# A change to a kernel

A Trainium2 kernel in raw Bass. Each change is traced through the code before it is run; then its result is given, and at the end why.

## The inputs

From the reference program:

~~~python
D_MODEL = 2048
BATCH = 1
SEQ = 256
DEPTH = 2
D_MIX = D_MODEL
GROUP = D_MIX // 4
MLA_HEADS = 4
MLA_NOPE = 128
MLA_ROPE = 64
MLA_V = GROUP // MLA_HEADS
MLA_QK = MLA_NOPE + MLA_ROPE
Q_LORA = 512
KV_LORA = 256
ROPE_BASE = 10000.0
ATT_BLOCK = 128
SC_WIDTH = GROUP
SC_K = 3
CF_WIDTH = GROUP
CF_K = 31
RET_HEADS = 4
RET_DV = GROUP // RET_HEADS
RET_DK = RET_DV // 2
RET_CHUNK = 128
D_FF = 5632
FFN_K = 3
PLE_DIM = 256
EPS = 1e-6
IN_SIZES = (Q_LORA, KV_LORA, MLA_ROPE,
            SC_WIDTH, SC_WIDTH, SC_WIDTH,
            CF_WIDTH, CF_WIDTH,
            RET_HEADS * RET_DK, RET_HEADS * RET_DK,
            RET_HEADS * RET_DV, RET_HEADS * RET_DV)
N_IN = sum(IN_SIZES)
F32 = jnp.float32
D_MIX_2 = D_MODEL
N_GROUPS = 4
GROUP_W = D_MIX_2 // N_GROUPS
HEAD_DIM = 128
N_HEADS = GROUP_W // HEAD_DIM
DIFF_QK_DIM = HEAD_DIM // 2
MOBA_BLOCK = 256
MOBA_TOPK = 3
MOBA_Q_CHUNK = 64
GLA_DK = HEAD_DIM // 2
GLA_DV = HEAD_DIM
GLA_RANK = 16
GLA_TAU = 16.0
Q_BLOCK = 128
def setup_inputs(seed=0):
    out = dict(first_inputs(seed))
    for name, value in second_inputs(seed + 1).items():
        if name != "x":
            out[name + "_2"] = value
    return out
def setup_inputs(seed=0):
    import zlib
    import numpy as np
    out = dict(_drawn_inputs(seed))
    spreads = {}
    factors = {'g_qa': 8.0,
     'g_kva': 8.0,
     'g_qn': 8.0,
     'g_kn': 8.0,
     'g_cf_ln': 5.729,
     'b_cf_ln': 6.252,
     'g_ret': 6.941,
     'g_ffn': 2.857,
     'g_pe': 8.0,
     'norm_g_2': 4.63,
     'fox_fb_2': 64.0,
     'diff_lam_2': 6.033,
     'diff_norm_g_2': 8.0,
     'gla_ba_2': 5.877,
     'gla_norm_g_2': 8.0,
     'final_norm_g_2': 7.635}
    for name, (base, spread) in spreads.items():
        noise = np.random.default_rng([zlib.crc32(name.encode()), seed]).standard_normal(out[name].shape)
        drawn = base * np.exp(spread * noise) if base else spread * noise
        out[name] = jnp.asarray(drawn.astype(out[name].dtype))
    for name, factor in factors.items():
        out[name] = (out[name] * factor).astype(out[name].dtype)
    return out
~~~

## The kernel

This version passes the check below. Parts that the changes do not touch are left out, as marked.

~~~python
from contextlib import ExitStack
import numpy as np
import concourse.bass as bass
from concourse import mybir
F32 = mybir.dt.float32
F32R = mybir.dt.float32r
I32 = mybir.dt.int32
ALU = mybir.AluOpType
ACT = mybir.ActivationFunctionType
AX = mybir.AxisListType.X
P = 128
T = 256
GROUP = 512
D = 2048
DC = D // P
L = 2
F = 5632
FC = F // P
NG = 4
# ... lines 20 to 25 stand in the diff
PI = float(np.pi)
LEVELS = (128, 64, 32, 16, 8, 4, 2, 1)
FINE = (16, 8, 4, 2, 1, 0)
A_ZQ, A_ZKV, A_ZKR, A_SCB, A_SCC, A_SCH, A_CFA, A_CFG, A_RQ, A_RK, A_RV, A_RG = (
    0, 512, 768, 832, 1344, 1856, 2368, 2880, 3392, 3648, 3904, 4416)
B_FQ, B_FF, B_FG, B_DQ, B_MQ, B_GQ, B_GA, B_GG = 0, 1536, 1540, 2052, 4100, 6148, 7172, 7188
def rotation(half, group):
    m = np.zeros((P, P), np.float32)
    for base in range(0, P, group):
        for i in range(half):
            m[base + half + i, base + i] = -1.0
            m[base + i, base + half + i] = 1.0
    return m
def rope_rows(rot, group):
    inv = (np.float32(500000.0) ** (-np.arange(0, rot, 2, dtype=np.float32) / np.float32(rot))).astype(np.float32)
    ang = (np.arange(T, dtype=np.float32)[:, None] * inv[None, :]).astype(np.float32)
    cos, sin = np.ones((P, T), np.float32), np.zeros((P, T), np.float32)
    for base in range(0, P, group):
        for i in range(rot):
# ... lines 45 to 87 left out
VECTORS = (("g_mix", 16), ("g_qa", 4), ("g_kva", 2), ("g_qn", 2), ("g_kn", 2), ("w_sc", 12), ("w_cf", 124),
           ("b_cf", 4), ("g_cf_ln", 4), ("b_cf_ln", 4), ("g_ret", 4), ("g_ffn", 16), ("w_ffn_conv", 264),
           ("g_pe", 16), ("norm_g_2", 16), ("fox_fb_2", 1), ("diff_norm_g_2", 1), ("gla_ba_2", 2),
           ("gla_norm_g_2", 1), ("final_norm_g_2", 16))
def vector_places():
    at, places, n = {}, [], 0
    for name, per in VECTORS:
        for l in range(1 if name == "final_norm_g_2" else L):
            at[name, l] = n
            places.append((name, l, per, n))
# ... lines 98 to 100 left out
def packed_vectors(inputs):
    packed = np.zeros((P, VECTOR_COLUMNS), np.float32)
    for name, l, per, at in vector_places()[1]:
        v = inputs[name] if name == "final_norm_g_2" else inputs[name][l]
        if name in ("w_sc", "w_cf", "w_ffn_conv"):
# ... lines 106 to 116 left out
def slab_table():
    table = []
    def add(key, name, l, kt, m, count, cols, k0=0):
        table.append((key, name, l, kt, m, count, cols[:count], k0))
    for l in range(L):
# ... lines 122 to 124 left out
        add(("cfa", l), "w_in", l, DC, P, 4, straight(A_CFA))
# ... lines 126 to 150 left out
def streams_both(key):
    return key[0] in ("zq", "zkr", "cfg", "cfa", "wo", "up", "down", "pg", "wout", "gla", "misc", "fox", "diff", "moba", "gates")
# ... lines 153 to 164 left out
    rows = w[k0 * P:(k0 + kt) * P].reshape(kt, P, -1)
    return np.stack([rows[:, :, c:c + m].transpose(1, 0, 2).reshape(P, kt * m) for c in cols])
class Run:
    def __init__(self, slabs, kt, m, count, src, loop, first):
        self.slabs, self.kt, self.m, self.count, self.src, self.loop = slabs, kt, m, count, src, loop
        self.first = first
        self.head = self.tail = 0
def build(nc, d, out):
    with ExitStack() as ctx:
        _build(nc, d, out, ctx)
    return nc
def _build(nc, d, out, ctx):
    def sb(name, shape, dt=F32):
        return ctx.enter_context(nc.sbuf_tensor(name, shape, dt))
    x = sb("x", [P, DC, T])
    H = sb("H", [P, DC, 2 * T], F32R)
    area_raw = nc.sbuf_tensor("raw", [P, RAW, 2048], F32)
    raw = area_raw.__enter__()
    area_raw.__exit__(None, None, None)
    wlo = sb("wlo", [P, RAW, 2048], F32R)
    whi = sb("whi", [P, RAW, 2048], F32R)
    cst = sb("cst", [P, CONST_W])
    cols = sb("cols", [P, VECTOR_COLUMNS])
    ones = sb("ones", [P, P])
    eps = sb("eps", [P, 1])
    eps_q = sb("eps_q", [P, 1])
    inv_q = sb("inv_q", [P, 8])
    g_qk = sb("g_qk", [P, L])
    trig = sb("trig", [P, 4, T])
    neglam = sb("neglam", [P, L])
    lamv = sb("lamv", [P, 8])
    wa2 = trig[0:16, 0:L, :]
    pT_hl = sb("pT_hl", [P, L, 2, 2 * T], F32R)
    sqacc = sb("sqacc", [P, T])
    sqtmp = sb("sqtmp", [P, T])
    rms = sb("rms", [P, T])
    act_f = sqtmp
    rstd = sb("rstd", [P, 2 * T])
    tmp = sb("tmp", [P, 4, T])
    soft = sb("soft", [P, 2, 384])
    stat = sb("stat", [P, 16])
    counted = sb("unused", [P, 3])
    inv_rms = sb("inv_rms", [P, 8])
    zeros = sb("zeros", [1, 384], mybir.dt.bfloat16)
    probT = sb("probT", [P, 384])
    vtok = sb("vtok", [P, T])
    w4 = sb("w4", [P, 4, T])
    small = sb("small", [P, T])
    small2 = sb("small2", [P, T])
# ... lines 214 to 231 left out
    def S(name):
        if name not in sems:
            sems[name] = ctx.enter_context(nc.semaphore(name))
        return sems[name]
# ... lines 236 to 239 left out
    def col(name, l, k=0):
        at = col_at[name, l] + k
        return cols[:, at:at + 1]
    HANDED = ("wo", "pg", "wout", "rg", "gates")
    runs, by, h_free = [], {}, {}
    sources = {"qn": cq, "qr": cq, "kv": cq[:, 4:6, :]}
    for key, _, _, kt, m, count, _, _ in slab_table():
# ... lines 247 to 252 left out
        by[key] = Run(d[slab_name(key)], kt, m, count, src, loop, sum(r.count for r in runs))
# ... lines 254 to 259 left out
        runs.append(by[key])
    def run_of(n):
        for r in runs:
            if r.first <= n < r.first + r.count:
                return r
        return None
    def groups(eng, r, tail):
        full = (r.count - max(tail, r.tail)) // 4 if r.loop else 0
        for k in range(4 * r.head):
            yield k // 4, k % 4
        if full >= 2:
            with eng.Fori(r.head, full) as i:
                for j in range(4):
                    yield i, j
        else:
            full = r.head
        for k in range(4 * full, r.count):
            yield k // 4, k % 4
    def at_run(r, i, j, ahead=0):
        return run_of(r.first + 4 * i + j + ahead) if isinstance(i, int) else r
    Y_ORDER = [list(range(DC)),
               [0, 1, 2, 3, 4, 5, 6, 7, 8, 9, 12, 13, 14, 15, 10, 11]]
# ... lines 282 to 287 stand in the diff
    MOBA_ROPES = (0, 4, 2, 6)
    decays = tmp[:, 2:4, :]
    fox_at = slice(32, 32 + 2 * HEADS)
    fox_f, fox_ln, fox_cum = sqacc[fox_at, :], sqtmp[fox_at, :], rstd[fox_at, :]
    fox_keys = z[fox_at, 0:HEADS, :]
    SWAP_8 = list(range(8, 16)) + list(range(8)) + list(range(16, 32))
    SWAP_16 = list(range(16, 32)) + list(range(16))
    def following(l):
        return ("g_mix", 1) if l == 0 else ("norm_g_2", 0)
    def advance(beside, stages=2):
        for _ in range(stages if beside is not None else 0):
            next(beside, None)
    def finish(beside):
        for _ in beside:
            pass
    block = ctx.enter_context(nc.Block())
    @block.sync
    def _(sp):
        sp.dma_start(raw[:, 0, :], runs[0].slabs[0]).then_inc(S("raw0"), 16)
# ... lines 307 to 325 left out
    def _(pool):
# ... lines 327 to 332 left out
        done = {"sq": 0, "add": 0, "norm": 0, "g": 0, "tap": 0}
        def square_sum(final, chunks=DC):
            done["norm"] += 1
            pool.wait_ge(S("norm_sum"), done["norm"])
            if done["g"]:
                pool.wait_ge(S("g_ready"), 1 + done["g"])
            if done["tap"]:
                pool.wait_ge(S("cf_pool"), done["tap"])
            for c in range(chunks):
                pool.wait_ge(*final(c))
                if c > 1:
                    pool.wait_ge(S("pool_add"), done["add"])
                pool.tensor_tensor((sqtmp if c else sqacc)[:], x[:, c, :], x[:, c, :],
                                   ALU.mult).then_inc(S("pool_sq"), 1)
                done["sq"] += 1
                if c:
                    pool.wait_ge(S("pool_sq"), done["sq"])
                    ins = pool.tensor_tensor(sqacc[:], sqacc[:], sqtmp[:], ALU.add)
                    if c < chunks - 1:
                        ins.then_inc(S("pool_add"), 1)
                        done["add"] += 1
                    else:
                        ins.then_inc(S("square_sum"), 1)
        def slab_of(key):
            return lambda c: (S("evac"), by[key].first + c + 1)
        def activations(l, g):
            r = by["up", l, g]
            base = (l * NG + g) * GC
            pool.wait_ge(S("square_sum"), done["norm"])
            for i, j in groups(pool, r, 2):
                if j % 2 == 0:
                    continue
                pair = 2 * i + j // 2
                pool.wait_ge(S("evac"), r.first + 4 * i + j + 1)
                pool.wait_ge(S("gate_silu"), 1 + base + pair + 1)
                pool.wait_ge(S("g_ready"), 1 + base + pair)
                pool.tensor_tensor(act_f[:], tmp[:, 3, :], tmp[:, 2, :], ALU.mult).then_inc(S("act_f32"), 1)
                pool.wait_ge(S("g_hi"), base + pair + 1)
                gg = G[:, g % 2, bass.ds(pair, 1), :].rearrange("p a t -> p (a t)")
                pool.tensor_tensor(gg[:, T:2 * T], act_f[:], gg[:, 0:T].bitcast(F32),
# ... lines 373 to 392 stand in the diff
            done["g"] += NG * GC
            square_sum(slab_of(("down", l, NG - 1)))
            square_sum(lambda c: (S("gated"), DC * l + c + 1))
        for l in range(L):
            for c in range(2):
                for i in range(4):
                    n = 8 * l + 4 * c + i
                    pool.wait_ge(S("level_exp"), n + 1)
                    if n:
                        pool.wait_ge(S("level_done"), n)
                    for u in range(2):
                        pool.tensor_tensor(w4[:, 2 * u, :], z[:, 2 + c, :], decays[:, u, :], ALU.mult)
                        ins = pool.tensor_tensor(w4[:, 2 * u + 1, :], z[:, c, :], decays[:, u, :], ALU.mult)
                    ins.then_inc(S("level_ready"), 1)
            pool.wait_ge(S("tables_in"), 32)
            for k, (key, chunk, cos) in enumerate([(("diff", l), c, "cos_diff") for c in DIFF_ROPES]
                                                  + [(("moba", l), c, "cos_moba") for c in MOBA_ROPES]):
                pool.wait_ge(S("evac"), by[key].first + chunk - CHUNK[key[0]] + 2)
                if 8 * l + k:
                    pool.wait_ge(S("rope_pair"), 8 * l + k)
                both = C(cos).rearrange("p (a t) -> p a t", a=1).to_broadcast([P, 2, T])
                pool.tensor_tensor(decays, z[:, chunk:chunk + 2, :], both, ALU.mult).then_inc(S("rope_cos"), 1)
            square_sum(slab_of(("wout", l)), DC if l == 0 else DC - 1)
    @block.tensor
    def _(pe):
        cnt = {}
        def nth(name):
            cnt[name] = cnt.get(name, 0) + 1
            return cnt[name]
        def run(key, operand=None, beside=None, base=None, free=None, order=None):
            r = by[key]
            for i, j in groups(pe, r, 0):
# ... lines 425 to 431 left out
                for at in range(r.kt):
                    k = at if order is None else order[at]
                    if at == r.kt * 6 // 8:
                        advance(beside, 1)
# ... lines 436 to 450 left out
                advance(beside, 1)
# ... lines 452 to 473 left out
        def norm_sum():
            k = nth("norm")
# ... lines 476 to 481 left out
            pe.wait_ge(S("square_sum"), k - 1)
            pe.matmul(pX[:, 0:T], ones[:], sqacc[:], start=True, stop=True).then_inc(S("norm_sum"), 1)
        def norm_beside(late=0):
            for _ in range(1 + late):
                yield
            norm_sum()
            yield
        def gate_norm(l):
            yield
            pe.wait_ge(S("evac"), by["pe", l].first + 2)
            norm_sum()
            yield
# ... lines 494 to 524 left out
        def spread(places):
            pe.wait_ge(S("inverted"), nth("spread"))
            for dst, c in places:
                last = pe.matmul(dst, inv_rms[:, c:c + 1].to_broadcast([P, P]), C("ident"),
# ... lines 529 to 535 left out
                          skip_group_check=True)
                for h in range(HEADS):
                    last = pe.matmul(pX[:, 4 * t + h:4 * t + h + 1], w4[:, h, tok], ones[:, 0:1], start=False,
                                     stop=True, skip_group_check=True)
            last.then_inc(S("key_sums"), 1)
        def query_sums(l):
            pe.wait_ge(S("query_sq"), 2 * (l + 1))
            for t in range(2):
                tok = slice(t * P, (t + 1) * P)
                for p in range(2):
                    pe.matmul(pT[:, 4 * t + 2 * p:4 * t + 2 * p + 2], rstd[:, p * T + t * P:p * T + (t + 1) * P],
                              C("halves"), start=True, stop=False, skip_group_check=True)
                    for h in (2 * p, 2 * p + 1):
                        last = pe.matmul(pT[:, 4 * t + h:4 * t + h + 1], w4[:, h, tok], ones[:, 0:1], start=False,
                                         stop=True, skip_group_check=True)
            last.then_inc(S("query_sums"), 1)
        def turn_halves(lhs, srcs, to):
            for o, src in enumerate(srcs):
                last = pe.matmul(to[:, o * T:(o + 1) * T], lhs, src, start=True, stop=True, skip_group_check=True)
# ... lines 555 to 561 stand in the diff
        def channel_squares(l):
            pe.wait_ge(S("cf_sq"), l + 1)
            for t in range(2):
                for c in range(4):
                    last = pe.matmul(pX[:, t:t + 1], z[:, 16 + c, t * P:(t + 1) * P], ones[:, 0:1], start=c == 0,
                                     stop=c == 3, skip_group_check=True)
            last.then_inc(S("cf_sums"), 1)
        def ret_scores(l, h):
            half = slice(64 * (h % 2), 64 * (h % 2) + 64)
            rk, rq = z[half, 18 + h // 2, :], z[half, 16 + h // 2, :]
            pe.wait_ge(S("rope_done"), 2 * (l + 1))
            if h:
                pe.wait_ge(S("probT"), 8 * l + 4 + h)
            pe.matmul(pT[:, 0:T], rk[:, 0:P], rq, start=True, stop=False, skip_group_check=True)
            pe.matmul(pT[:, T:384], rk[:, P:T], rq[:, P:T], start=False, stop=True,
                      skip_group_check=True).then_inc(S("ret_scores"), 1)
        def scores(pairs, wait):
            k = nth("scores")
            pe.wait_ge(*wait)
# ... lines 581 to 608 left out
        def weighted(chunk, values):
# ... lines 610 to 612 left out
            if nth("weighted") > 1:
                pe.wait_ge(S("o_taken"), cnt["weighted"] - 1)
# ... lines 615 to 672 left out
        def o_spread(half):
            pe.wait_ge(S("o_inv"), cnt["o_sums"])
            if nth("o_spread") > 1:
                pe.wait_ge(S("o_normed"), cnt["o_spread"] - 1)
            for c in range(4):
                last = pe.matmul(pX[:, c * P:(c + 1) * P], inv_rms[:, 4 * half + c:4 * half + c + 1].to_broadcast([P, P]),
# ... lines 679 to 685 left out
        def behind_first(l, s):
# ... lines 687 to 728 left out
            if s in (25, 26):
                pe.wait_ge(S("evac"), by["ret", l].first + 6 + 2 * (s - 25))
                pe.wait_ge(S("masked"), cnt["scores"])
# ... lines 732 to 758 left out
        def after_slab(l, s):
# ... lines 760 to 785 left out
            if 30 <= s < 38:
# ... lines 787 to 789 left out
                scores([(z[half, 20 + h, :], z[half, 24 + h, :])], (S("masked"), cnt["scores"]))
# ... lines 791 to 843 left out
            run(("gla", l), h_ready(hbase), norm_beside(), 0)
            for key, base in MIXED[1:]:
                run((key, l), None, None, base)
            hbase += DC
            run(("wout", l), y_ready(hbase, 1), order=Y_ORDER[1])
            hbase += DC
        pe.wait_ge(S("square_sum"), nth("norm") - 1)
        for t in range(2):
            pe.matmul((pS, pT)[t][:, 0:1], sqacc[:, t * P:(t + 1) * P], ones[:, 0:1], start=True, stop=False,
                      skip_group_check=True)
        pe.wait_ge(S("last_square"), 1)
        for t in range(2):
            last = pe.matmul((pS, pT)[t][:, 0:1], w4[:, 0, t * P:(t + 1) * P], ones[:, 0:1], start=False, stop=True,
                             skip_group_check=True)
        last.then_inc(S("last_sums"), 1)
        pe.wait_ge(S("last_inverse"), 1)
        for t in range(2):
            last = pe.matmul(pX[:, t * P:(t + 1) * P], inv_rms[:, t:t + 1].to_broadcast([P, P]), C("ident"),
                             start=True, stop=True, skip_group_check=True)
# ... lines 863 to 869 stand in the diff
        def link(ins):
            k = nth("link")
            ins.then_inc(S("act_order"), 1)
            act.wait_ge(S("act_order"), k)
        def split_hi(r, i, j, ahead):
            rr = at_run(r, i, j, ahead)
            if rr is None:
                return
            n = r.first + j + ahead
            if ahead and isinstance(i, int) and n + 4 * i == AHEAD:
                return
            w = rr.kt * rr.m
            act.wait_ge(S(f"raw{n % RAW}"), 16 * (n // RAW + 1 + i))
            act.activation(whi[:, n % RAW, 0:w], raw[:, n % RAW, 0:w], ACT.Copy).then_inc(S("hi_ready"), 1)
        def run(key, beside=None, base=None, last=None):
            r = by[key]
            for i, j in groups(act, r, AHEAD):
                if not (isinstance(i, int) and r.first + j + 4 * i == 0):
                    act.wait_ge(S("slab_done"), r.first + j + 4 * i)
                handing = last is not None and isinstance(i, int) and 4 * i + j == r.count - 1
                if handing:
                    last(0, 12)
                    yield i, j
# ... lines 893 to 898 left out
                yield i, j
                advance(beside)
            act.wait_ge(S("slab_done"), r.first + r.count)
        def root(dst, src, mean):
            act.activation(dst, src, ACT.Sqrt, scale=mean, bias=eps[:]).then_inc(S("root"), 1)
        def norm():
            act.wait_ge(S("norm_sum"), nth("norm"))
            act.activation(rms[:], pX[:, 0:T], ACT.Sqrt, scale=1.0 / D, bias=eps[:]).then_inc(S("rms"), 1)
        def h_hi(src, name, base):
            for c in range(DC):
                if name:
                    act.wait_ge(S(name), base + c + 1)
                act.activation(H[:, c, 0:T], src(c), ACT.Copy).then_inc(S("h_hi"), 1)
        def x_hi(g, l, name, base, lo=0, hi=DC, handed=None):
            for c in range(lo, hi):
# ... lines 914 to 918 left out
                act.activation(H[:, c, 0:T], x[:, c, :], ACT.Copy, scale=col(g, l, c)).then_inc(S("h_hi"), 1)
        def exp_rows(unit):
            k = nth("exp")
            act.wait_ge(S("row_max"), k)
            for b, (lo, hi) in enumerate(((0, P), (P, 384))):
                last = act.activation(soft[:, unit, lo:hi], soft[:, unit, lo:hi], ACT.Exp,
                                      bias=stat[:, 4 * unit + b:4 * unit + b + 1],
                                      accum_out=stat[:, 4 * unit + 2 + b:4 * unit + 3 + b])
            last.then_inc(S("exp"), 1)
        def take_values(chunk, frm):
            act.wait_ge(S("values_turned"), nth("values"))
            act.activation(z[:, chunk:chunk + 2, :].rearrange("p a t -> p (a t)"), frm[:], ACT.Copy).then_inc(S("values"), 1)
        def take_head_probs():
            act.wait_ge(S("probs_turned"), nth("take"))
            act.wait_ge(S("head_pv"), nth("v") - 1)
            act.activation(probT[:], pT[:, 0:384], ACT.Copy).then_inc(S("probT"), 1)
        def take_o(dst):
            act.wait_ge(S("head_pv"), cnt["v"])
            act.activation(dst, pO[:, 0:T], ACT.Copy).then_inc(S("o_taken"), 1)
        def squares(dst, src, name, wait):
# ... lines 939 to 944 stand in the diff
            if s == 6:
                act.wait_ge(S("lora_sums"), l + 1)
                for g, width in ((0, 512), (2, 256)):
                    last = act.activation(inv_rms[:, g:g + 2], pX[:, g:g + 2], ACT.Sqrt, scale=1.0 / width, bias=eps[:])
                last.then_inc(S("root"), 1)
            if s == 12 and l == 0:
                set_up()
            if 7 <= s < 11:
                act.wait_ge(S("evac"), by["cfg", l].first + s - 6)
                act.activation(z[:, 8 + s - 7, :], z[:, 8 + s - 7, :], ACT.Sigmoid).then_inc(S("cf_gate"), 1)
            if s == 8:
                act.wait_ge(S("lora_f32"), l + 1)
                act.activation(cq[:, :, 0:T], z[:, 0:6, :], ACT.Copy).then_inc(S("cq_hi"), 1)
            if s == 9:
                squares(z[:, 6, :], small[:], "rope_key_sq", (S("evac"), by["zkr", l].first + 1))
            if s == 15:
                act.wait_ge(S("unit_taken"), 4 * l + 2)
                squares(w4[:], z[:, 8:12, :], "key_sq", (S("rope_key_sq"), l + 1))
            if s == 16:
# ... lines 964 to 966 left out
                act.activation(inv_rms[:], pX[:, 0:8], ACT.Sqrt, scale=1.0 / 192, bias=eps[:]).then_inc(S("root"), 1)
# ... lines 968 to 971 left out
            if s == 18:
                act.wait_ge(S("query_sums"), l + 1)
                act.activation(inv_q[:], pT[:, 0:8], ACT.Sqrt, bias=eps_q[:]).then_inc(S("query_root"), 1)
# ... lines 975 to 991 left out
            if s == 38:
                act.wait_ge(S("cf_sums"), l + 1)
                act.activation(inv_rms[:, 0:2], pX[:, 0:2], ACT.Sqrt, scale=1.0 / 512, bias=eps[:]).then_inc(S("root"), 1)
            if s == 40:
                for c in range(4):
                    act.wait_ge(S("cf_scaled"), 4 * l + c + 1)
                    act.activation(y[:, 8 + c, :], z[:, 24 + c, :], ACT.Silu,
                                   bias=col("b_cf_ln", l, c)).then_inc(S("cf_y"), 1)
            if 38 <= s:
                act.wait_ge(S("evac"), by["rg", l].first + s - 37)
                act.activation(z[:, 12 + s - 38, :], z[:, 12 + s - 38, :], ACT.Silu).then_inc(S("silu"), 1)
            if s == 40:
                act.wait_ge(S("evac"), by["sc", l].first + 12)
                act.wait_ge(S("cf_y"), 4 * (l + 1))
                for c in range(12):
                    act.wait_ge(S("h_free"), h_free["rg", l] + c // 4 + 1)
                    act.activation(H[:, c, 0:T], y[:, c, :], ACT.Copy).then_inc(S("h_hi"), 1)
            if s == 41:
                for c in range(12, 16):
# ... lines 1011 to 1016 stand in the diff
            act.wait_ge(S("lam_sums"), 4)
            act.activation(lamv[:, 4:8], lamv[:, 0:4], ACT.Exp).then_inc(S("lam_exp"), 1)
            act.wait_ge(S("p_in"), 16)
            act.activation(pT_hl[:, :, :, 0:T], z[:, 16:20, :].rearrange("p (l c) t -> p l c t", l=L),
                           ACT.Copy).then_inc(S("p_hi"), 1)
        def unit(key, pairs, chunk):
            r = by[key]
            act.wait_ge(S("slab_done"), r.first)
            act.wait_ge(S("evac"), r.first)
            for p in range(pairs):
                act.wait_ge(S("unit_out"), 4 * key[1] + (p if key[0] == "kv" else 3) + 1)
                b = bank[(by["kv", key[1]].first + p) % 4]
                act.activation(z[:, chunk + 2 * p:chunk + 2 * p + 2, :].rearrange("p a t -> p (a t)"), b[:],
                               ACT.Copy).then_inc(S("unit_taken"), 1)
        def log_sigmoids(l):
            act.wait_ge(S("decay_x"), 2 * (l + 1))
            act.wait_ge(S("fox_x"), l + 1)
            act.activation(fox_ln, fox_f, ACT.Abs)
            link(act.activation(w4[:, 0:2, :], tmp[:, 0:2, :], ACT.Abs))
            act.activation(fox_ln, fox_ln, ACT.Exp, scale=-1.0)
            link(act.activation(w4[:, 0:2, :], w4[:, 0:2, :], ACT.Exp, scale=-1.0))
            act.activation(fox_ln, fox_ln, ACT.Ln, bias=1.0).then_inc(S("fox_ln"), 1)
            act.activation(w4[:, 0:2, :], w4[:, 0:2, :], ACT.Ln, bias=1.0).then_inc(S("decay_ln"), 1)
        def level_exps(n):
            act.wait_ge(S("level_diff"), n + 1)
            link(act.activation(decays, decays, ACT.Abs))
            act.activation(decays, decays, ACT.Exp, scale=-1.0).then_inc(S("level_exp"), 1)
        def gla_mid(pair):
# ... lines 1045 to 1047 left out
            for e in range(2):
                last = act.activation(soft[:, e, P:T], (pS, pT)[e][:, P:T], ACT.Copy, scale=0.125)
            last.then_inc(S("gla_mid"), 1)
        def gla_take(l, c):
            act.wait_ge(S("gla_pv"), 2 * l + c + 1)
            for e in range(2):
                left, right = ((pS, pT), (pX, pO))[e]
                act.activation(y[:, 12 + 2 * c + e, 0:P], left[:, 384:512], ACT.Copy)
                last = act.activation(y[:, 12 + 2 * c + e, P:T], right[:, 384:512], ACT.Copy)
# ... lines 1057 to 1060 left out
        def o_root():
            act.wait_ge(S("o_sums"), nth("o_root"))
            act.activation(inv_rms[:], pX[:, 0:8], ACT.Sqrt, scale=1.0 / P, bias=eps[:]).then_inc(S("o_root"), 1)
        def silu(l, first, count, done):
            act.wait_ge(S("evac"), by["gates", l].first + done)
# ... lines 1066 to 1117 left out
        def y_split(l, k):
            act.wait_ge(S("y_gated"), 16 * l + (k + 5 if k < 10 else k - 9 if k < 14 else k + 1))
            c = Y_ORDER[1][k]
            act.activation(H[:, c, 0:T], y[:, c, :], ACT.Copy).then_inc(S("h_hi"), 1)
        def scaled_outputs(lo, hi):
            for c in range(lo, hi):
# ... lines 1124 to 1126 left out
                act.activation(z[:, c, :], x[:, c, :], ACT.Copy,
                               scale=col("final_norm_g_2", 0, c)).then_inc(S("scaled_x"), 1)
# ... lines 1129 to 1143 left out
        norm()
        for l in range(L):
# ... lines 1146 to 1154 left out
            for g in range(NG + 1):
                if g < NG:
                    base = (l * NG + g) * GC
                    for i, j in run(("up", l, g)):
                        pair = base + 2 * i + j // 2
                        if g == 0 and isinstance(i, int) and i == 0 and j == 0:
                            norm()
# ... lines 1162 to 1164 left out
                        else:
                            act.wait_ge(S("act_f32"), 1 + pair + 1)
                            act.activation(G[:, g % 2, bass.ds(2 * i + j // 2, 1), 0:T].rearrange("p a t -> p (a t)"),
                                           act_f[:], ACT.Copy).then_inc(S("g_hi"), 1)
# ... lines 1169 to 1173 left out
            for _, u in run(("pe", l)):
                for p in range(3):
                    act.wait_ge(S("pe_out"), 6 * l + 3 * u + p + 1)
                    b = aux[p] if u else bank[(by["pe", l].first + 2 + p) % 4]
                    act.activation(z[:, 8 * u + 2 * p:8 * u + 2 * p + 2, :].rearrange("p a t -> p (a t)"), b[:],
                                   ACT.Copy).then_inc(S("pe_taken"), 1)
            for i, j in run(("pg", l), last=lambda lo, hi, l=l: x_hi(*following(l), "gated", DC * l, lo, hi, ("pg", l))):
                if isinstance(i, int) and i == 0 and j == 0:
                    norm()
                act.wait_ge(S("evac"), by["pg", l].first + 4 * i + j + 1)
                act.activation(tmp[:, 1, :], tmp[:, 0, :], ACT.Sigmoid).then_inc(S("pe_gate"), 1)
            norm()
# ... lines 1186 to 1189 left out
        for l in range(L):
# ... lines 1191 to 1201 left out
            if l == 0:
                norm()
        act.wait_ge(S("last_sums"), 1)
        for t in range(2):
            last = act.activation(inv_rms[:, t:t + 1], (pS, pT)[t][:, 0:1], ACT.Sqrt, scale=1.0 / D, bias=eps[:])
        last.then_inc(S("last_root"), 1)
    @block.vector
    def _(dve):
        cnt = {}
        def nth(name):
            cnt[name] = cnt.get(name, 0) + 1
            return cnt[name]
# ... lines 1214 to 1227 left out
                              ALU.subtract).then_inc(S("lo_ready"), 1)
        def run(key, beside=None, base=None, last=None):
            r = by[key]
            for i, j in groups(dve, r, AHEAD):
                handing = last is not None and isinstance(i, int) and 4 * i + j == r.count - 1
                if handing:
                    last(0, 12)
                dve.wait_ge(S("slab_done"), r.first + j + 4 * i + 1)
                yield i, j, bank[(r.first + j) % 4]
                if handing:
                    last(12, DC)
                if base is not None:
                    (before_first if key[0] in STAGES else before_split)(key[1], base + 4 * i + j)
                split_lo(r, i, j, AHEAD)
                if base is not None:
                    (after_first if key[0] in STAGES else after_split)(key[1], base + 4 * i + j)
                advance(beside)
        def folded(dst, b, m=P):
            return dve.tensor_reduce(dst, b[0:m, :].rearrange("p (h t) -> p t h", h=2), AX, ALU.add)
        def to_z(key, chunk, m=P, scaled=True, beside=None, base=None, taps=None):
            for i, j, b in run(key, beside, base):
                advance(taps, 0 if 4 * i + j == 0 else 2)
                o = z[0:m, (chunk + 4 * i + j) % 32, :]
                if streams_both(key):
                    link(folded(o, b, m))
                    dve.tensor_tensor(o, o, rms[0:m, :], ALU.mult).then_inc(S("evac"), 1)
                elif scaled:
                    dve.tensor_tensor(o, b[0:m, 0:T], rms[0:m, :], ALU.mult).then_inc(S("evac"), 1)
                else:
                    dve.tensor_copy(o, b[0:m, 0:T]).then_inc(S("evac"), 1)
        def rooted(n=T, o=0):
            dve.wait_ge(S("root"), nth("root"))
            link(dve.reciprocal(rstd[:, o:o + n], rstd[:, o:o + n]))
        def inverse():
            dve.wait_ge(S("rms"), nth("rms"))
            link(dve.reciprocal(rms[:], rms[:]))
        def invert(columns):
            dve.wait_ge(S("root"), nth("root"))
            dve.reciprocal(inv_rms[:, 0:columns], inv_rms[:, 0:columns]).then_inc(S("inverted"), 1)
        def x_lo(g, l, lo=0, hi=DC):
            h0 = DC * ((cnt["h"] if lo else nth("h")) - 1)
            for c in range(lo, hi):
                dve.wait_ge(S("h_hi"), h0 + c + 1)
                dve.scalar_tensor_tensor(H[:, c, T:2 * T], x[:, c, :], col(g, l, c), H[:, c, 0:T].bitcast(F32),
# ... lines 1272 to 1274 left out
        def y_lo(block_, lo, hi):
            for k in range(lo, hi):
                c = Y_ORDER[block_][k]
                dve.wait_ge(S("h_hi"), DC * cnt["h"] + k + 1)
# ... lines 1279 to 1284 left out
                dve.tensor_tensor(xc, xc, b[:, T:2 * T], ALU.add).then_inc(S("evac"), 1)
            loops_end(by[key])
        def link_in_loop(ins, i, j, per=1, at=0):
            k = cnt.get("looplink", 0) + (4 * i + j) * per + at + 1
            ins.then_inc(S("dve_loop_order"), 1)
            dve.wait_ge(S("dve_loop_order"), k)
        def loops_end(r, per=1):
            cnt["looplink"] = cnt.get("looplink", 0) + r.count * per
        def mask_max(unit, scale):
            k = nth("mask")
            dve.wait_ge(S("scores"), k)
            link(dve.scalar_tensor_tensor(soft[:, unit, :], pS[:, 0:384], scale, C("causal"), ALU.mult, ALU.add),
# ... lines 1297 to 1317 left out
        def rope_two(pair, cos, sin, px):
            dve.wait_ge(S("rotated"), nth("rot"))
            turned = tmp[:, 0:2, :]
            cos, sin = (a.rearrange("p (a t) -> p a t", a=1).to_broadcast([P, 2, T]) for a in (cos, sin))
# ... lines 1322 to 1333 left out
        def cf_taps(l):
            for c in DVE_CF:
                u, o = z[:, 28 + c, :], z[:, 24 + c, :]
                link(dve.tensor_scalar(o, u, col("w_cf", l, 30 * 4 + c), col("b_cf", l, c), ALU.mult, ALU.add),
                     "cf_taps")
                yield
                for s in range(1, 31):
                    link(dve.scalar_tensor_tensor(o[:, s:T], u[:, 0:T - s], col("w_cf", l, (30 - s) * 4 + c),
                                                  o[:, s:T], ALU.mult, ALU.add), "cf_taps")
                    yield
        def lora_scaled(l):
            dve.wait_ge(S("spread"), nth("spread"))
            for c in range(6):
                ins = dve.scalar_tensor_tensor(z[:, c, :], z[:, c, :], col("g_qa", l, c) if c < 4 else col("g_kva", l, c - 4),
# ... lines 1348 to 1353 left out
        def turn_gains(l):
            dve.tensor_tensor(g_qk[:, l:l + 1], col("g_qn", l), col("g_kn", l), ALU.mult).then_inc(S("g_qk"), 1)
            dve.tensor_scalar(vtok[:, 0:P], C("rot_mla"), col("g_kn", l, 1), None, ALU.mult)
            dve.tensor_scalar(vtok[:, P:T], C("rot_mla"), col("g_qn", l, 1), None, ALU.mult).then_inc(S("turn_gains"), 1)
        def key_rope(l):
            dve.wait_ge(S("rotated"), nth("rot"))
            dve.wait_ge(S("trig"), 1)
            dve.scalar_tensor_tensor(small2[:], small[:], col("g_kn", l, 1), trig[:, 0, :], ALU.mult, ALU.mult)
# ... lines 1362 to 1374 left out
        def query_turned(l):
# ... lines 1376 to 1378 left out
            cos, sin = (trig[:, a, :].rearrange("p (a t) -> p a t", a=1).to_broadcast([P, 2, T]) for a in range(2))
            link(dve.tensor_tensor(turned, pS[:].rearrange("p (a t) -> p a t", a=2), sin, ALU.mult))
            link(dve.scalar_tensor_tensor(pair, pair, col("g_qn", l, 1), cos, ALU.mult, ALU.mult))
# ... lines 1382 to 1387 left out
        def ret_normed(l, first):
            dve.wait_ge(S("o_spread"), nth("o_spread"))
            for e in range(2):
                h = first + e
                ins = dve.scalar_tensor_tensor(y[:, 12 + h, :], y[:, 12 + h, :], col("g_ret", l, h),
# ... lines 1393 to 1409 left out
        def after_first(l, s):
            if l == 0 and 2 <= s < 12:
                advance(setting, 1)
# ... lines 1413 to 1450 left out
            if s == 39:
                dve.wait_ge(S("spread"), nth("spread"))
                for c in range(4):
                    o = z[:, 24 + c, :]
                    dve.scalar_tensor_tensor(o, o, col("g_cf_ln", l, c), pX[:, 0:T],
# ... lines 1456 to 1458 left out
        def decay_inputs(l):
            dve.wait_ge(S("decay_logits"), l + 1)
            for c in range(2):
                dve.tensor_scalar(tmp[:, c, :], pX[:, c * T:(c + 1) * T], col("gla_ba_2", l, c), None,
                                  ALU.add).then_inc(S("decay_x"), 1)
            dve.tensor_scalar(fox_f, small[fox_at, :], col("fox_fb_2", l)[fox_at], None,
# ... lines 1465 to 1489 left out
        def level_diffs(c, i, n):
            if n:
                dve.wait_ge(S("level_ready"), n)
            for u in range(2):
                half = LEVELS[2 * i + u]
                cum = (small2, small)[c][:].rearrange("p (n w) -> p n w", w=2 * half)
                ref = cum[:, :, half - 1:half].to_broadcast([P, T // (2 * half), 2 * half])
                ins = dve.tensor_tensor(decays[:, u, :].rearrange("p (n w) -> p n w", w=2 * half), cum, ref, ALU.subtract)
            ins.then_inc(S("level_diff"), 1)
        def gla_softened(pair, e):
# ... lines 1500 to 1504 left out
            sums = vtok[:, 0:64].rearrange("p (k a t) -> p k a t", k=2, a=1).to_broadcast([P, 2, 4, 32])
            where = C("block32").rearrange("p (a j t) -> p a j t", a=1, j=4).to_broadcast([P, 2, 4, 32])
# ... lines 1507 to 1523 left out
        def rope_pair(key, chunk, swap, sin):
# ... lines 1525 to 1528 left out
            both = sin.rearrange("p (a t) -> p a t", a=1).to_broadcast([P, 2, T])
            link(dve.stream_shuffle(turned, pair, swap))
            link(dve.tensor_tensor(turned, turned, both, ALU.mult))
            dve.wait_ge(S("rope_cos"), cnt["rope_cos"])
            link(dve.tensor_tensor(pair, decays, turned, ALU.add), "rope_pair")
        def gated(l, first, gate, count, scale=1.0):
            dve.wait_ge(S("silu"), nth("silu"))
            for c in range(count):
                dve.scalar_tensor_tensor(y[:, first + c, :], y[:, first + c, :], scale, z[:, gate + c, :],
# ... lines 1538 to 1563 left out
        def after_split(l, s):
# ... lines 1565 to 1576 left out
            if s in (25, 26):
                o_normed(12 + 2 * (s - 25), col("gla_norm_g_2", l))
# ... lines 1579 to 1584 left out
            if s in (42, 43):
                o_normed(4 + 2 * (s - 42), col("diff_norm_g_2", l))
# ... lines 1587 to 1598 left out
        def setup():
# ... lines 1600 to 1607 left out
            for g in range(2):
                link(dve.tensor_scalar(tmp[:, 2, :], z[:, 23, :], inv[:, g:g + 1], None, ALU.mult))
                for s, shift in ((0, 0.25), (1, 0.0)):
# ... lines 1611 to 1614 left out
                    yield
# ... lines 1616 to 1620 left out
                    yield
# ... lines 1622 to 1626 left out
            yield
# ... lines 1628 to 1647 left out
            dve.wait_ge(*((S("x_square"), n) if n else (S("x_squares"), 2)))
            dve.tensor_tensor(y[:, a:a + 4, :], y[:, a:a + 4, :], y[:, b:b + 4, :], ALU.add).then_inc(S("x_squares"), 1)
        split_lo(r0, 0, 3, 0)
        inverse()
        for l in range(L):
            for key, base in FIRST[:2]:
                if key == "zq":
                    to_z((key, l), 0, base=base)
                else:
                    for i, j, b in run((key, l), None, base):
                        link(folded(small[:], b))
                        dve.tensor_tensor(small[:], small[:], rms[:], ALU.mult).then_inc(S("evac"), 1)
            to_z(("cfg", l), 8, base=7)
            taps = cf_taps(l)
            for i, j, b in run(("cfa", l), None, 11):
                c = 4 * i + j
                dve.wait_ge(S("cf_gate"), 4 * l + c + 1)
                link(folded(z[:, 28 + c, :], b))
                link(dve.tensor_tensor(z[:, 28 + c, :], z[:, 28 + c, :], rms[:], ALU.mult))
                dve.tensor_tensor(z[:, 28 + c, :], z[:, 28 + c, :], z[:, 8 + c, :], ALU.mult).then_inc(S("evac"), 1)
                if c:
                    advance(taps, 5)
            n = by["kv", l].first
            for key, base, at, chunk in (("kv", 15, n + 3, 14), ("qn", 16, n + 1, 2), ("qr", 17, n + 2, 4)):
                for _ in run((key, l), None, base):
                    dve.tensor_copy(z[:, chunk:chunk + 2, :].rearrange("p a t -> p (a t)"),
                                    bank[at % 4][:]).then_inc(S("evac"), 1)
                    advance(taps, 3)
            to_z(("ret", l), 16, base=18, taps=taps)
            for i, j, b in run(("sc", l), None, 26):
                k = 4 * i + j
                if k == 8:
                    finish(taps)
                advance(taps, 3)
                if k < 8:
                    scaled(y[:, 4 + k, :] if k < 4 else z[:, 4 + k, :], b).then_inc(S("evac"), 1)
                else:
                    c = k - 8
                    link(scaled(tmp[:, 3, :], b))
                    u, o = z[:, 8 + c, :], tmp[:, 2, :]
                    link(dve.tensor_tensor(u, u, tmp[:, 3, :], ALU.mult))
                    link(dve.tensor_scalar(o, u, col("w_sc", l, 8 + c), None, ALU.mult))
                    for s in (1, 2):
                        link(dve.scalar_tensor_tensor(o[:, s:T], u[:, 0:T - s], col("w_sc", l, (2 - s) * 4 + c),
                                                      o[:, s:T], ALU.mult, ALU.add))
                    dve.tensor_tensor(y[:, 4 + c, :], y[:, 4 + c, :], o, ALU.mult).then_inc(S("evac"), 1)
            to_z(("rg", l), 12, base=38)
            nth("h")
            residual(("wo", l), lambda lo, hi, l=l: x_lo("g_ffn", l, lo, hi))
            for g in range(NG + 1):
                if g < NG:
                    base = (l * NG + g) * GC
                    wc = col_at["w_ffn_conv", l] + g * GC
                    for i, j, b in run(("up", l, g)):
                        pr = 2 * i + j // 2
                        s = j % 2
                        tap = [cols[:, bass.ds(wc + t * 2 * FC + s * FC + pr, 1)] for t in range(3)]
# ... lines 1705 to 1712 left out
                        link_in_loop(dve.tensor_scalar(o, f, tap[2], None, ALU.mult), i, j, 4, 2)
                        link_in_loop(dve.scalar_tensor_tensor(o[:, 1:T], f[:, 0:T - 1], tap[1], o[:, 1:T],
                                                              ALU.mult, ALU.add), i, j, 4, 3)
                        dve.scalar_tensor_tensor(o[:, 2:T], f[:, 0:T - 2], tap[0], o[:, 2:T],
# ... lines 1717 to 1723 left out
                dve.tensor_copy(z[:, 8 * j + 6:8 * j + 8, :].rearrange("p a t -> p (a t)"), b[:]).then_inc(S("evac"), 1)
# ... lines 1725 to 1730 left out
                dve.tensor_tensor(tmp[:, 0, :], tmp[:, 0, :], rms[:], ALU.mult).then_inc(S("evac"), 1)
# ... lines 1732 to 1743 left out
                        dve.tensor_tensor(small[0:64, :], small[0:64, :], rms[0:64, :], ALU.mult).then_inc(S("evac"), 1)
# ... lines 1745 to 1754 left out
        token = pX[:, 0:T].rearrange("p (a t) -> p a t", a=1).to_broadcast([P, 4, T])
# ... lines 1756 to 1777 left out
~~~

## The check

Each version is built for the chip and then run in the instruction-level simulator with its race detector on. The run must end, and the outputs must be finite and agree with the reference within bounds. A version can fail by a data race, a semaphore race, a deadlock, NaN or inf, wrong values, a read of memory that it has not written, or a refusal by the build. The simulator fills memory that was never written with NaN and refuses most reads of bytes that still belong to an earlier tile.

## Change 1, to the kernel above

~~~diff
--- before.py
+++ after.py
@@ -20,6 +20,7 @@
 GC = FC // NG
 HEADS = 4
 DVE_CF, POOL_CF = (0, 1), (2, 3)
+TAP_RING = 4
 EPS = 1e-6
 RAW = 4
 AHEAD = 3
@@ -282,6 +283,7 @@
     FIRST = (("zq", 0), ("zkr", 6), ("cfg", 7), ("cfa", 11), ("kv", 15), ("qn", 16), ("qr", 17), ("ret", 18),
              ("sc", 26), ("rg", 38))
     STAGES = [key for key, _ in FIRST]
+    product = y[:, 12:12 + TAP_RING, :]
     MIXED = (("gla", 0), ("misc", 8), ("fox", 9), ("diff", 21), ("moba", 33), ("gates", 45))
     CHUNK = {"gla": 0, "fox": 8, "diff": 20, "moba": 0, "gates": 12}
     DIFF_ROPES = (20, 24, 22, 26)
@@ -373,20 +375,17 @@
                                    ALU.subtract).then_inc(S("g_ready"), 1)
         for l in range(L):
             for c in POOL_CF:
-                pool.wait_ge(S("evac"), by["cfa", l].first + c + 1)
-                u, o = z[:, 28 + c, :], z[:, 24 + c, :]
-                if c == POOL_CF[0]:
-                    if done["norm"]:
-                        pool.wait_ge(S("square_sum"), done["norm"])
-                for s in range(31):
-                    if done["tap"]:
+                o = z[:, 24 + c, :]
+                if c == POOL_CF[0] and done["norm"]:
+                    pool.wait_ge(S("square_sum"), done["norm"])
+                for s in range(1, 31):
+                    pool.wait_ge(S("cf_product"), done["tap"] + 1)
+                    pool.wait_ge(S("cf_bias"), len(POOL_CF) * l + c - POOL_CF[0] + 1)
+                    if s > 1:
                         pool.wait_ge(S("cf_pool"), done["tap"])
+                    pool.tensor_tensor(o[:, s:T], o[:, s:T], product[:, done["tap"] % TAP_RING, s:T],
+                                       ALU.add).then_inc(S("cf_pool"), 1)
                     done["tap"] += 1
-                    w = col("w_cf", l, (30 - s) * 4 + c).to_broadcast([P, T - s])
-                    pool.tensor_tensor(sqtmp[:, s:T], u[:, 0:T - s], w, ALU.mult).then_inc(S("cf_product"), 1)
-                    pool.wait_ge(S("cf_product"), done["tap"])
-                    before = o[:, s:T] if s else col("b_cf", l, c).to_broadcast([P, T])
-                    pool.tensor_tensor(o[:, s:T], before, sqtmp[:, s:T], ALU.add).then_inc(S("cf_pool"), 1)
             square_sum(slab_of(("wo", l)))
             for g in range(NG):
                 activations(l, g)
@@ -555,7 +554,7 @@
             last.then_inc(S("rotated"), 1)
         def channel_sums(l):
             pe.wait_ge(S("cf_taps"), 31 * len(DVE_CF) * (l + 1))
-            pe.wait_ge(S("cf_pool"), 31 * len(POOL_CF) * (l + 1))
+            pe.wait_ge(S("cf_pool"), 30 * len(POOL_CF) * (l + 1))
             for c in range(4):
                 last = pe.matmul(pX[:, 0:T], ones[:], z[:, 24 + c, :], start=c == 0, stop=c == 3)
             last.then_inc(S("cf_sum"), 1)
@@ -863,7 +862,7 @@
         last.then_inc(S("last_spread"), 1)
     @block.scalar
     def _(act):
-        cnt = {}
+        cnt, tapping = {}, []
         def nth(name):
             cnt[name] = cnt.get(name, 0) + 1
             return cnt[name]
@@ -939,6 +938,12 @@
             act.wait_ge(*wait)
             act.activation(dst, src, ACT.Square).then_inc(S(name), 1)
         def beside_first(l, s):
+            if s == 12:
+                tapping.append(tap_products(l))
+            if 12 <= s < 29:
+                advance(tapping[-1], 4 if s < 28 else 100)
+            if s == 29:
+                act.wait_ge(S("cf_pool"), 30 * len(POOL_CF) * (l + 1))
             if s == 5:
                 squares(w4[:], z[:, 0:4, :], "lora_part", (S("evac"), by["zq", l].first + 6))
                 squares(z[:, 12:14, :], z[:, 4:6, :], "lora_sq", (S("lora_part"), l + 1))
@@ -1011,6 +1016,20 @@
                     act.wait_ge(S("ret_gated"), 4 * l + c - 11)
                     act.wait_ge(S("slab_done"), by["rg", l].first + 4)
                     act.activation(H[:, c, 0:T], y[:, c, :], ACT.Copy).then_inc(S("h_hi"), 1)
+        def tap_products(l):
+            for c in POOL_CF:
+                u, o = z[:, 28 + c, :], z[:, 24 + c, :]
+                act.wait_ge(S("evac"), by["cfa", l].first + c + 1)
+                act.activation(o, u, ACT.Identity, scale=col("w_cf", l, 30 * 4 + c),
+                               bias=col("b_cf", l, c)).then_inc(S("cf_bias"), 1)
+                yield
+                for s in range(1, 31):
+                    n = nth("product") - 1
+                    if n >= TAP_RING:
+                        act.wait_ge(S("cf_pool"), n - TAP_RING + 1)
+                    act.activation(product[:, n % TAP_RING, s:T], u[:, 0:T - s], ACT.Copy,
+                                   scale=col("w_cf", l, (30 - s) * 4 + c)).then_inc(S("cf_product"), 1)
+                    yield
         def set_up():
             act.wait_ge(S("angles"), 4)
             act.activation(trig[:], trig[:], ACT.Sin).then_inc(S("trig"), 1)
~~~

### Trace

1. The hunks, in order.
 - Constant `TAP_RING = 4`.
 - Name `product = y[:, 12:12 + TAP_RING, :]`, that is y chunks 12 to 15, four slots of T = 256.
 - Pool tap loop: the multiplications, `sqtmp` scratch, the `evac` wait and tap 0 go; 30 adds per channel remain, waiting on `cf_product`, `cf_bias` and `cf_pool`.
 - PE `channel_sums`: 31 becomes 30 in the `cf_pool` threshold.
 - ACT: `tapping` list.
 - `beside_first`: the generator starts at s = 12, advances to s = 28, and s = 29 waits on `cf_pool`.
 - `tap_products(l)`: writes z[26], z[27] and `product`, increments `cf_bias` and `cf_product`.

2. Counts on Pool. `POOL_CF = (2, 3)`, `range(1, 31)` is 30 trips, so 60 `cf_pool` increments per layer. PE waits `30 * 2 * (l+1)` = 60, then 120, and ACT at s = 29 waits for the same. `square_sum` waits `cf_pool` at `done["tap"]`, which is 60 and then 120. All three agree with the increments. Another `cf_pool` wait in an omitted line cannot be checked; the printed ones match.

3. Generator length. Each channel yields once for the bias and 30 times for products: 62 items for two channels. s = 12 to 27 is 16 slabs of 4, or 64 advances, so the generator ends by s = 27 and the 100 at s = 28 only exhausts it. In layer 1, s = 12 appends a fresh generator, and `tapping[-1]` selects it. `nth("product")` keeps counting in `cnt`, so layer 1 begins with n = 60.

4. Ring reuse. ACT writes slot `n % 4` after `cf_pool >= n - 3`.
 - n = 0 to 3: no `cf_pool` wait, the ring has not used these slots yet.
 - n = 4: waits for 1, the completion of add 0, the last reader of slot 0.
 - n = 30 (first of channel 3): slot 2, waits for 27, which is add 26, also slot 2.
 - n = 59: slot 3, waits for 56, add 55, slot 3.
 - n = 60: slot 0, waits for 57, add 56, slot 0.
 On Pool, add number t reads `product[:, t % 4]` after `cf_product >= t + 1`. ACT is strict FIFO according to the Trainium skill's TensorE page, and all `cf_product` increments come from ACT, so t + 1 means product t is complete. Written and read ranges are both `s:T`. No unwritten bytes are read.

5. The accumulator `o`. ACT writes the whole of z[24 + c] with `scale*u + bias`, which is old taps 0 combined: old s = 0 used column `30*4 + c` and `b_cf`. The new bias call uses the same column. Product s uses `(30 - s)*4 + c` and shifts `u[:, 0:T - s]` to `s:T`, as before. Pool waits `cf_bias` at `2*l + c - 1`: 1 and 2 in layer 0, 3 and 4 in layer 1, matching two increments per layer in order. Could consecutive adds on Pool overlap? For s > 1 each add waits `cf_pool` at `done["tap"]`, the completion of the previous one. For s = 1 the previous add is on another chunk. The sum is the same up to rounding.

6. `u` availability. ACT waits `evac` at `cfa.first + c + 1`. The third DVE write of z[28 + c] carries that `evac`, and earlier ones are linked. Pool no longer reads `u`, so the removed `evac` wait leaves nothing behind. `sqtmp` is no longer touched here; `square_sum` retains its own `norm_sum`, `g_ready` and `cf_pool` waits, so removal only relaxes.

7. Legality. `ACT.Copy` with `scale=col(...)` is already used in `x_hi`. `ACT.Identity` takes a [P, 1] scale and bias; the Trainium skill's ScalarE page says ACTIVATE accepts per-partition pointers for both and lists identity as filler in every set. All operands are SBUF. Pool's add touches SBUF only, so its PSUM ban does not apply.

8. y chunks 12 to 15: who else uses them? Within stage one, the sc body writes y[4] to y[7], `cf_y` writes y[8] to y[11], and retention uses y[12 + h] through `ret_normed`. The retention outputs must come after the last Pool read. The ACT wait at s = 29 covers all 60 adds before any later ACT write. The exact slabs of the retention `take_o` calls are left out, but retention follows the four MLA heads on `probT` (`8 * l + 4 + h`), and its values are available only with the ret slabs ending at s = 25. The printed lines show no write to y[12:16] between s = 12 and s = 29. For layer 1, layer 0's last readers are ACT's own `H` copies at s = 41 and the DVE `y_lo`; ACT's layer-1 write follows `evac` of a layer-1 cfa slab, which DVE issues and completes after its earlier, wo-gating reads. That closes the reuse.

9. z[26], z[27] before ACT writes them. ret goes to z[16..23], cfg to z[8..11], kv, qn and qr below 16. In layer 1, the previous readers are ACT's own Silu and work preceding the layer's cfa `evac`. No clash is printed.

10. Can ACT's new waits cycle? At s = 12 the first item waits for `evac` of cfa index 2, which is slab s = 13, one slab ahead. What does slab 13 need from ACT? Its `hi` is split with `AHEAD = 3`, at s = 10. The DVE body waits `cf_gate` at `4*l + 3`, given at s = 9. PE's bank for slab 13 was emptied at slab 9. So the printed requirements of slab 13 precede ACT's wait.

11. One thing sits behind that wait: `if s == 12 and l == 0: set_up()` comes after the tap block, so `trig`, `lam_exp` and `p_hi` in layer 0 now follow `evac` of slab 13. Would DVE need `trig` before that evac? `key_rope` waits `S("trig")`, and if called from `after_first` at s <= 12 it would lock with ACT. The body of `after_first` from s = 12 on is left out. The printed part shows only `setting` advanced for 2 <= s < 12, which supplies the angles. Key squares are at s = 15 and key sums at s = 16, so nothing printed forces `key_rope` as early as 12. The question stays open but no printed line makes the cycle.

12. Later stalls. At s = 13, n = 4 waits on Pool add 0. Pool needs only `square_sum` of its own earlier work, `cf_product` and `cf_bias`; it needs nothing later from ACT, so it always drains. In layer 1 that `square_sum` also precedes ACT's `norm`, hence precedes s = 12. At item 31 (s = 19) the wait is for slab 14, long past. The s = 29 wait needs 60 products, all issued by s = 27. No cycle.

13. Weighing. Counts, ring, ranges and arithmetic all close. The riskiest new access is ACT's write to `product` in y[12:16]; `act.wait_ge(S("cf_pool"), n - TAP_RING + 1)` closes its reuse, and the s = 29 wait closes the handover to retention. The remaining doubt is the s = 12 wait ahead of `set_up`, which would be a deadlock if hidden DVE code asked for `trig` that early. The forecast is a pass.

Verdict before the run: it passes the check (chance of passing: 70 in 100).

### Result

The version passed the check.

## Why change 1 passed

A near version was refused by the build:

~~~text
AssertionError: ran out of SBUF while allocating tensor y (dt.float32[128, 16, 256]); need 16384B, have 11552B (base=217792, top=229344)
  line 1792, in kernel: build(nc, aps, out)
  line 175, in build: _build(nc, d, out, ctx)
  line 219, in _build: y = area_y.__enter__()
~~~

From that version to this one (the hunks that bear on the fault; 5 others are left out):

~~~diff
--- before.py
+++ after.py
@@ -20,6 +20,6 @@
 GC = FC // NG
 HEADS = 4
-DVE_CF, POOL_CF = (0,), (1, 2, 3)
-TAP_RING = 6
+DVE_CF, POOL_CF = (0, 1), (2, 3)
+TAP_RING = 4
 EPS = 1e-6
 RAW = 4
@@ -185,5 +185,4 @@
     wlo = sb("wlo", [P, RAW, 2048], F32R)
     whi = sb("whi", [P, RAW, 2048], F32R)
-    product = sb("product", [P, TAP_RING, T])
     cst = sb("cst", [P, CONST_W])
     cols = sb("cols", [P, VECTOR_COLUMNS])
@@ -285,4 +284,5 @@
              ("sc", 26), ("rg", 38))
     STAGES = [key for key, _ in FIRST]
+    product = y[:, 12:12 + TAP_RING, :]
     MIXED = (("gla", 0), ("misc", 8), ("fox", 9), ("diff", 21), ("moba", 33), ("gates", 45))
     CHUNK = {"gla": 0, "fox": 8, "diff": 20, "moba": 0, "gates": 12}
@@ -941,6 +941,8 @@
             if s == 12:
                 tapping.append(tap_products(l))
-            if 12 <= s < 35:
-                advance(tapping[-1], 4 if s < 34 else 100)
+            if 12 <= s < 29:
+                advance(tapping[-1], 4 if s < 28 else 100)
+            if s == 29:
+                act.wait_ge(S("cf_pool"), 30 * len(POOL_CF) * (l + 1))
             if s == 5:
                 squares(w4[:], z[:, 0:4, :], "lora_part", (S("evac"), by["zq", l].first + 6))
~~~

The easiest place to break is storage for the product ring. The near version allocated `product = sb("product", [P, TAP_RING, T])` with `TAP_RING = 6`: 6 × 256 × 4 = 6144 bytes per partition. The build then refused `y`: it needs 16384 bytes and has 11552 (229344 − 217792), 4832 short. A separate ring of four would still take 4096 bytes and leave 13600, so shrinking it alone would not have been enough. Dropping the allocation gives 11552 + 6144 = 17696, or 1312 to spare. The deciding rule comes from the message: each tensor must fit in what is left.

The passing version adds no bytes: `product = y[:, 12:12 + TAP_RING, :]` views y chunks 12 to 15, which is why four slots are the limit. Sharing brings its own risk, since retention normalises `y[:, 12 + h, :]`. ACT's order and `act.wait_ge(S("cf_pool"), 30 * len(POOL_CF) * (l + 1))` at `s == 29` hold ACT's later writes there until all 60 adds of the layer are done. Within the ring, `act.wait_ge(S("cf_pool"), n - TAP_RING + 1)` frees each slot before reuse. The retention copies into y are left out, so their place after that wait is likely, supported by the race detector's clean run. The near run shows the space limit only; the sharing without the `s == 29` wait was not run.

On a chip. No chip run of this version is shown, and a pass in the simulator leaves that open.

The trace in hindsight. The forecast was right. Step 8 decided it, with step 4: the ring lives in y and is drained before retention takes the chunks over. Two steps have false words. Step 11 says the printed part of `after_first` "shows only `setting` advanced"; the block `if s == 39:` with its `spread` wait is printed too. Step 12 says Pool "needs only" earlier work, `cf_product` and `cf_bias`; for s > 1 it also waits on its own `cf_pool`, which makes no cycle. Step 8 rested on left-out retention copies, and step 11 on the left-out `after_first` body. The run settles the doubt about `set_up` moving behind the tap wait: no deadlock in the simulator.

To carry over. When a new ring is laid over chunks of an existing tensor to fit SBUF, check that the ring fits in those chunks, that each slot's reuse waits for its last reader, and that the chunks' next owner waits for the final reader.
